# A change to a kernel

A Trainium2 kernel in Tile for eight cores. Each change is traced through the code before it is run; then its result is given, and at the end why.

## The reference

~~~python
import jax, jax.numpy as jnp
from jax import lax
import numpy as np
D_MODEL = 2048
BATCH = 1
SEQ = 256
DEPTH = 1
HEAD_DIM = 128
N_HEADS_MOBA = D_MODEL // (2 * HEAD_DIM)
N_HEADS_FOX = D_MODEL // (2 * HEAD_DIM)
MOBA_WIDTH = N_HEADS_MOBA * HEAD_DIM
FOX_WIDTH = N_HEADS_FOX * HEAD_DIM
MOBA_BLOCK = 256
MOBA_TOPK = 3
MOBA_Q_CHUNK = 64
FOX_Q_BLOCK = 128
D_FF = 4 * D_MODEL
RMS_EPS = 1e-6
IN_WIDTHS = (MOBA_WIDTH, MOBA_WIDTH, MOBA_WIDTH,
             FOX_WIDTH, FOX_WIDTH, FOX_WIDTH,
             N_HEADS_FOX,
             D_MODEL, D_MODEL)
D_IN = sum(IN_WIDTHS)
kernel_name = "moba_fox_gated_hybrid_layer"
def rms_norm(x, g):
    xf = x.astype(jnp.float32)
    y = xf * lax.rsqrt(jnp.mean(xf * xf, axis=-1, keepdims=True) + RMS_EPS)
    return (y * g.astype(jnp.float32)).astype(x.dtype)
def split_heads(t, n_heads):
    b, s, _ = t.shape
    return t.reshape(b, s, n_heads, HEAD_DIM).transpose(0, 2, 1, 3)
def merge_heads(t):
    b, h, s, d = t.shape
    return t.transpose(0, 2, 1, 3).reshape(b, s, h * d)
def to_chunks(a, c):
    a = a.reshape(a.shape[:2] + (a.shape[2] // c, c) + a.shape[3:])
    return jnp.moveaxis(a, 2, 0)
def from_chunks(a):
    a = jnp.moveaxis(a, 0, 2)
    return a.reshape(a.shape[:2] + (a.shape[2] * a.shape[3],) + a.shape[4:])
def alibi_slopes(n_heads):
    return jnp.exp2(-8.0 * jnp.arange(1, n_heads + 1, dtype=jnp.float32) / n_heads)
def moba_attention(q, k, v):
    b, h, s, d = q.shape
    s_pad = -(-s // MOBA_BLOCK) * MOBA_BLOCK
    pad = ((0, 0), (0, 0), (0, s_pad - s), (0, 0))
    q, k, v = jnp.pad(q, pad), jnp.pad(k, pad), jnp.pad(v, pad)
    nb = s_pad // MOBA_BLOCK
    n_sel = min(MOBA_TOPK, nb)
    scale = HEAD_DIM ** -0.5
    slopes = alibi_slopes(h)[None, :, None]
    kb = k.reshape(b, h, nb, MOBA_BLOCK, d)
    vb = v.reshape(b, h, nb, MOBA_BLOCK, d)
    kmean = jnp.mean(kb.astype(jnp.float32), axis=3)
    gate = jnp.einsum('bhtd,bhnd->bhtn', q.astype(jnp.float32), kmean)
    q_blk = jnp.arange(s_pad) // MOBA_BLOCK
    past = jnp.arange(nb)[None, :] < q_blk[:, None]
    gate = jnp.where(past, gate, -jnp.inf)
    top_vals, sel = lax.top_k(gate, n_sel)
    valid = jnp.isfinite(top_vals)
    bi = jnp.arange(b)[:, None, None, None]
    hi = jnp.arange(h)[None, :, None, None]
    blk_off = jnp.arange(MOBA_BLOCK)
    def chunk(args):
        ci, qc, selc, validc = args
        q_pos = ci * MOBA_Q_CHUNK + jnp.arange(MOBA_Q_CHUNK)
        own = (ci * MOBA_Q_CHUNK) // MOBA_BLOCK
        k_own = lax.dynamic_index_in_dim(kb, own, axis=2, keepdims=False)
        v_own = lax.dynamic_index_in_dim(vb, own, axis=2, keepdims=False)
        dist_own = (q_pos[:, None] - (own * MOBA_BLOCK + blk_off)[None, :])
        s_own = jnp.einsum('bhcd,bhsd->bhcs', qc, k_own).astype(jnp.float32) * scale
        s_own = s_own - slopes[..., None] * jnp.abs(dist_own).astype(jnp.float32)
        s_own = jnp.where(dist_own >= 0, s_own, -jnp.inf)
        k_sel = kb[bi, hi, selc]
        v_sel = vb[bi, hi, selc]
        s_sel = jnp.einsum('bhcd,bhcjsd->bhcjs', qc, k_sel).astype(jnp.float32) * scale
        sel_pos = selc[..., None] * MOBA_BLOCK + blk_off
        dist_sel = jnp.abs(q_pos[None, None, :, None, None] - sel_pos).astype(jnp.float32)
        s_sel = s_sel - slopes[..., None, None] * dist_sel
        s_sel = jnp.where(validc[..., None], s_sel, -jnp.inf)
        c, j = selc.shape[2], selc.shape[3]
        scores = jnp.concatenate([s_sel.reshape(b, h, c, j * MOBA_BLOCK), s_own], axis=-1)
        p = jax.nn.softmax(scores, axis=-1).astype(v.dtype)
        p_sel = p[..., :j * MOBA_BLOCK].reshape(b, h, c, j, MOBA_BLOCK)
        p_own = p[..., j * MOBA_BLOCK:]
        return (jnp.einsum('bhcjs,bhcjsd->bhcd', p_sel, v_sel)
                + jnp.einsum('bhcs,bhsd->bhcd', p_own, v_own))
    nc = s_pad // MOBA_Q_CHUNK
    out = lax.map(chunk, (jnp.arange(nc), to_chunks(q, MOBA_Q_CHUNK),
                          to_chunks(sel, MOBA_Q_CHUNK), to_chunks(valid, MOBA_Q_CHUNK)))
    return from_chunks(out)[:, :, :s]
def forgetting_attention(q, k, v, f_logit, b_forget):
    b, h, s, d = q.shape
    scale = HEAD_DIM ** -0.5
    log_f = jax.nn.log_sigmoid(f_logit.astype(jnp.float32) + b_forget.astype(jnp.float32))
    c = jnp.cumsum(log_f, axis=1).transpose(0, 2, 1)
    key_pos = jnp.arange(s)
    def chunk(args):
        ci, qc, cq = args
        sc = jnp.einsum('bhcd,bhsd->bhcs', qc, k).astype(jnp.float32) * scale
        sc = sc + cq[..., None] - c[:, :, None, :]
        q_pos = ci * FOX_Q_BLOCK + jnp.arange(FOX_Q_BLOCK)
        sc = jnp.where(q_pos[:, None] >= key_pos[None, :], sc, -jnp.inf)
        p = jax.nn.softmax(sc, axis=-1).astype(v.dtype)
        return jnp.einsum('bhcs,bhsd->bhcd', p, v)
    nc = s // FOX_Q_BLOCK
    cq = c.reshape(b, h, nc, FOX_Q_BLOCK).transpose(2, 0, 1, 3)
    out = lax.map(chunk, (jnp.arange(nc), to_chunks(q, FOX_Q_BLOCK), cq))
    return from_chunks(out)
def setup_float32(seed: int = 0) -> dict:
    key = jax.random.key(0)
    ks = jax.random.split(key, 11)
    f32 = jnp.float32
    def normal(k, shape, scale):
        return jax.random.normal(k, shape, f32) * scale
    return {
        "x": normal(ks[0], (BATCH, SEQ, D_MODEL), 1.0),
        "norm_mix_g": 1.0 + normal(ks[1], (D_MODEL,), 0.02),
        "w_in": normal(ks[2], (D_MODEL, D_IN), D_MODEL ** -0.5),
        "b_forget": 2.0 + normal(ks[3], (N_HEADS_FOX,), 0.5),
        "w_proj_a": normal(ks[4], (MOBA_WIDTH, D_MODEL), MOBA_WIDTH ** -0.5),
        "w_proj_b": normal(ks[5], (FOX_WIDTH, D_MODEL), FOX_WIDTH ** -0.5),
        "w_out": normal(ks[6], (D_MODEL, D_MODEL), D_MODEL ** -0.5),
        "norm_mlp_g": 1.0 + normal(ks[7], (D_MODEL,), 0.02),
        "w_up": normal(ks[8], (D_MODEL, D_FF), D_MODEL ** -0.5),
        "w_down": normal(ks[9], (D_FF, D_MODEL), D_FF ** -0.5),
        "norm_final_g": 1.0 + normal(ks[10], (D_MODEL,), 0.02),
    }
def reference_float32(x, norm_mix_g, w_in, b_forget, w_proj_a, w_proj_b, w_out,
              norm_mlp_g, w_up, w_down, norm_final_g):
    split_idx = list(np.cumsum(IN_WIDTHS)[:-1])
    for _ in range(DEPTH):
        hn = rms_norm(x, norm_mix_g)
        z = hn @ w_in
        q_a, k_a, v_a, q_b, k_b, v_b, f_logit, g_a, g_b = jnp.split(z, split_idx, axis=-1)
        a = moba_attention(split_heads(q_a, N_HEADS_MOBA), split_heads(k_a, N_HEADS_MOBA),
                           split_heads(v_a, N_HEADS_MOBA))
        bfx = forgetting_attention(split_heads(q_b, N_HEADS_FOX), split_heads(k_b, N_HEADS_FOX),
                                   split_heads(v_b, N_HEADS_FOX), f_logit, b_forget)
        a = merge_heads(a) @ w_proj_a
        bfx = merge_heads(bfx) @ w_proj_b
        merged = jax.nn.sigmoid(g_a) * a + jax.nn.sigmoid(g_b) * bfx
        x = x + merged @ w_out
        hm = rms_norm(x, norm_mlp_g)
        x = x + jnp.square(jax.nn.relu(hm @ w_up)) @ w_down
    return rms_norm(x, norm_final_g)
_drawn_inputs = setup_float32
def setup_float32(seed=0):
    import zlib
    import numpy as np
    out = dict(_drawn_inputs(seed))
    spreads = {}
    factors = {'norm_mix_g': 5.752, 'norm_mlp_g': 3.209, 'norm_final_g': 2.87}
    for name, (base, spread) in spreads.items():
        noise = np.random.default_rng([zlib.crc32(name.encode()), seed]).standard_normal(out[name].shape)
        drawn = base * np.exp(spread * noise) if base else spread * noise
        out[name] = __import__('jax').numpy.asarray(drawn.astype(out[name].dtype))
    for name, factor in factors.items():
        out[name] = (out[name] * factor).astype(out[name].dtype)
    return out
def setup_inputs():
    return {k: jnp.asarray(v).astype(jnp.bfloat16) for k, v in setup_float32(0).items()}
def reference(**inputs):
    out = reference_float32(**{k: v.astype(jnp.float32) for k, v in inputs.items()})
    return jax.tree.map(lambda v: v.astype(jnp.bfloat16), out)
~~~

## The kernel

This version passes the check below. Parts that the changes do not touch are left out, as marked.

~~~python
import contextlib
import numpy as np
import ml_dtypes
from concourse import mybir, bass
BF = mybir.dt.bfloat16
F32 = mybir.dt.float32
F32R = mybir.dt.float32r
ALU = mybir.AluOpType
ACT = mybir.ActivationFunctionType
AX = mybir.AxisListType
D = 2048
KT = 16
EPS = 1e-6
SCALE = 128.0 ** -0.5
NEG = -1e30
ALL = ("core_a", "core_b", "hbm")
def input_shard_spec():
    return {
        "w_proj_a": (None, ALL),
        "w_proj_b": (None, ALL),
        "w_out": (None, ALL),
        "norm_mlp_g": (ALL,),
        "w_up": (None, ALL),
        "w_down": (ALL, None),
    }
def _consts():
    bf = ml_dtypes.bfloat16
    pick = np.eye(8).astype(bf)
    par = np.zeros((8, 4), np.float32)
    for c in range(8):
        if c < 4:
            par[c, 0] = 2.0 ** -(2 * c + 1)
            par[c, 1] = 2.0 ** -(2 * c + 2)
        else:
            par[c, 2] = -1.0
            par[c, 3] = -1.0
    return pick, par.astype(bf)
def kernel(tc, ins, outs):
    nc = tc.nc
    x = ins["x"]
    w_in = ins["w_in"]
    out = outs[0]
    pick_np, par_np = _consts()
    pick_d = nc.inline_tensor(pick_np, name="c_pick")
    par_d = nc.inline_tensor(par_np, name="c_par")
    V, S, T = nc.vector, nc.scalar, nc.tensor
    with (
        tc.sbuf_pool(name="w", bufs=1) as wp,
        tc.sbuf_pool(name="act", bufs=1) as ap,
        tc.sbuf_pool(name="tmp", bufs=2) as tp,
        tc.psum_pool(name="ps", bufs=8) as pp,
        tc.manual_schedule(engines={mybir.EngineType.PE, mybir.EngineType.DVE, mybir.EngineType.Activation, mybir.EngineType.SP}),
    ):
        def bank(name):
            return pp.tile([128, 512], F32, name=name, tag="ps")
        queued = []
        held = {}
        def wait_for(inst, name, why):
            tc.add_manual_dep(inst, name, mybir.DependencyInfo(mybir.DependencyClass.Sync, mybir.DependencyReason.DATA), reason=why)
        def mark(name, i):
            for inst in held.get(name, ()):
                wait_for(inst, i.ins.name, "exchange first")
        def load(dst, src, after=None, small=False):
            i = nc.sync.dma_start(out=dst, in_=src, allow_slow_non_contiguous=True)
            if small:
                return
            depth = 7 if len(queued) < 18 else 4
            if len(queued) >= depth:
                wait_for(i.ins, queued[-depth].name, "bounded load queue")
            if after:
                held.setdefault(after, []).append(i.ins)
            queued.append(i.ins)
        early = ap.tile([128, 384], BF, name="early")
        ones = ap.tile([128, 128], BF, name="ones")
        identr = ap.tile([128, 128], F32R, name="identr")
        pick = ap.tile([128, 8], BF, name="pick")
        par = ap.tile([128, 6], F32, name="par")
        prow = ap.tile([128, 6], BF, name="prow")
        gst = ap.tile([128, 128], BF, name="gst")
        g_my = ap.tile([128, 128], BF, name="g_my")
        g_mlp = ap.tile([128, 128], BF, name="g_mlp")
        g3 = ap.tile([128, 256], BF, name="g3")
        g3d = ap.tile([128, 8, 16], BF, name="g3d")
        x_sb = ap.tile([128, 2, D // 2], BF, name="x_sb")
        x_my = ap.tile([128, 256], BF, name="x_my")
        x_own = ap.tile([128, 2, 256], BF, name="x_own")
        xT = ap.tile([128, 8, 256], BF, name="xT")
        xm_src = ap.tile([128, 274], BF, name="xm_src")
        xm_all = ap.tile([128, 8, 274], BF, name="xm_all")
        wq = wp.tile([128, KT, 770], BF, name="wq", tag="wA")
        wg = wp.tile([128, KT, 2, 256], BF, name="wg", tag="wB")
        wpa = wp.tile([128, 8, 256], BF, name="wpa")
        wpb = wp.tile([128, 8, 256], BF, name="wpb")
        wo = wp.tile([128, KT, 256], BF, name="wo")
        wu = wp.tile([128, KT, 1024], BF, name="wu")
        ident = early[:, 0:128]
        tri = early[:, 128:256]
        mask = early[:, 256:384]
        P = nc.gpsimd
# ... lines 100 to 109 left out
        warm = ap.tile([128, 256], BF, name="warm")
        V.memset(warm[:], 1.0)
        epsb = ap.tile([128, 1], F32, name="epsb")
        V.memset(epsb[:], EPS)
        pid_dve = nc.vector.partition_id()
        w3 = w_in[:, :].rearrange("(k p) n -> p k n", p=128)
        xv = x[0, :, :].rearrange("(h p) d -> p h d", p=128)
        def load_x(c, halves=(0, 1)):
            hs = slice(halves[0], halves[-1] + 1)
            load(x_sb[:, hs, c * 512:(c + 1) * 512], xv[:, hs, c * 512:(c + 1) * 512], small=len(halves) == 1)
        def load_w(c, js, after=None):
            ks = slice(4 * c, 4 * c + 4)
            for j in js:
                load(wq[:, ks, j * 256:(j + 1) * 256], w3[:, ks, bass.ds(qoff + j * 1024, 256)], after)
# ... lines 124 to 131 left out
        pid_sp = nc.sync.partition_id()
# ... lines 133 to 165 left out
        wdA = wp.tile([128, 6, D], BF, name="wdA", tag="wA")
        wdB = wp.tile([128, 2, D], BF, name="wdB", tag="wB")
        wd = [wdA[:, f, :] for f in range(6)] + [wdB[:, f, :] for f in range(2)]
        for n in range(4):
            ns = slice(n * 512, n * 512 + 512)
            for c in range(0, 6, 2):
                load(wdA[:, c:c + 2, ns], wd3[:, c:c + 2, ns])
            load(wdB[:, :, ns], wd3[:, 6:8, ns])
        load(pick[:], pick_d[bass.ds(pid_sp, 1), :].broadcast_to([128, 8]), small=True)
        load(g3[:], ins["norm_final_g"][bass.ds(pid_sp * 256, 256)].unsqueeze(0).broadcast_to([128, 256]), small=True)
        load(g3d[:], ins["norm_final_g"][:].rearrange("(j c) -> j c", c=256)[:, 240:256].unsqueeze(0).broadcast_to([128, 8, 16]), small=True)
        groups = [list(range(8))]
        o_src = [ap.tile([128, 256], BF, name=f"o_src{h}") for h in range(2)]
        o_all = [ap.tile([128, 8, 256], BF, name=f"o_all{h}", tag=f"fo{h}") for h in range(2)]
        m_src = [ap.tile([128, 256], BF, name=f"m_src{h}") for h in range(2)]
        m_all = ap.tile([128, 8, 256], BF, name="m_all")
        m_half = [ap.tile([128, 8, 128], BF, name=f"m_half{t}") for t in range(2)]
        x2_src = [ap.tile([128, 256], BF, name=f"x2_src{h}") for h in range(2)]
        x2_half = [[ap.tile([128, 8, 128], BF, name=f"x2_half{h}{t}") for t in range(2)] for h in range(2)]
        xr_src = [ap.tile([128, 256], BF, name=f"xr_src{h}") for h in range(2)]
        st = ap.tile([128, 2], F32, name="st")
        st_all = ap.tile([128, 8, 2], F32, name="st_all")
        rs_src0 = ap.tile([128, 8, 256], BF, name="rsh_src")
        rs_own0 = ap.tile([128, 8, 256], BF, name="rsh_own")
        widths = (128, 64, 48)
        rs_src = [ap.tile([128, 8, w], BF, name=f"rs_src{n}") for n, w in enumerate(widths)]
        rs_own = [ap.tile([128, 8, w], BF, name=f"rs_own{n}") for n, w in enumerate(widths)]
        dr_src = [ap.tile([128, 64], BF, name=f"dr_src{n}") for n in range(2)]
        dr_all = [ap.tile([128, 8, 64], BF, name=f"dr_all{n}") for n in range(2)]
        f_src = [ap.tile([128, w // 2], F32, name=f"f_src{h}") for h, w in enumerate((260, 244))]
        f_all = [ap.tile([128, 8, w // 2], F32, name=f"f_all{h}") for h, w in enumerate((260, 244))]
        fb_src = [t[:].bitcast(BF) for t in f_src]
        fb_all = [t[:].bitcast(BF) for t in f_all]
        shared1 = [xm_all] + o_all + [m_all] + m_half + x2_half[0] + x2_half[1]
        shared2 = [st_all, rs_own0] + rs_own + dr_all + f_all
        with contextlib.ExitStack() as second:
            first = contextlib.ExitStack()
            cc = first.enter_context(tc.collective(replica_groups=groups, shared_outs=[t[:] for t in shared1], sems=10))
            sem_i = [0]
            def gather(dst, src):
                s = cc.sems[sem_i[0]]
                sem_i[0] += 1
                inc = cc.remote_dma_broadcast_einops(dst, src, remote_sem=s, repeat="R p f -> S p R f")
                cc.wait_inc(s, inc, acquire=[dst])
            def a2a(dst, src):
                s = cc.sems[sem_i[0]]
                sem_i[0] += 1
                inc = cc.remote_dma_broadcast_einops(dst, src, remote_sem=s, rearrange="R p S f -> S p R f")
                cc.wait_inc(s, inc, acquire=[dst])
            wps = bank("wps")
            for _ in range(10):
                T.matmul(wps[:, 0:256], lhsT=warm[:, 0:128], rhs=warm[:], start=True, stop=True)
            gT = ap.tile([128, 16], F32, name="gT")
            def gain_cols():
                gps = bank("gps")
                gpsb = gps[:].bitcast(BF)
                T.transpose(gpsb[:, 0:16], gst[0:16, :], early[0:16, 0:16])
                V.tensor_copy(gT[:], gpsb[:, 0:16])
            xm4 = xm_all[:].rearrange("p (h r) f -> p r h f", h=2)
            def xt(kk):
                if kk < 8:
                    return xT[:, kk, :].rearrange("p (h n) -> p h n", h=2)
                a = kk % 2
                return xm4[:, (kk - 8) // 2, :, a * 128:(a + 1) * 128]
            q_ps, k_ps = bank("q_ps"), bank("k_ps")
            v_ps = [bank("v_ps0"), bank("v_ps1")]
            ss = ap.tile([128, 2, 2], F32, name="ss")
# ... lines 233 to 246 left out
            def x_squares(c):
                for h in range(2):
                    sq = tp.tile([128, 512], BF, name="sq")
                    S.activation(sq[:], x_sb[:, h, c * 512:(c + 1) * 512], ACT.Square, accum_out=ss[:, h, c:c + 1])
            def x_chunk(c):
                x_tiles(4 * c)
                x_tiles(4 * c + 2)
                x_squares(c)
            def q_mm(kk, j):
                ps = (q_ps, k_ps)[j]
                for t in range(2):
                    o = j * 256 + t * 128
                    T.matmul(ps[:, t * 256:(t + 1) * 256].rearrange("p (h n) -> p h n", h=2), lhsT=wq[:, kk, o:o + 128], rhs=xt(kk),
                             start=kk == 0 and t == 0, stop=kk == KT - 1, skip_group_check=True)
            def v_mm(kk):
                w = 256 if kk < 4 else 258
                for h in range(2):
                    T.matmul(v_ps[h][:, 0:w], lhsT=xt(kk)[:, h, :], rhs=wq[:, kk, 512:512 + w],
                             start=kk == 0, stop=kk == KT - 1, skip_group_check=True)
            def f_mm(kk):
                for h in range(2):
                    T.matmul(v_ps[h][:, 256:258], lhsT=xt(kk)[:, h, :], rhs=wq[:, kk, 768:770],
                             start=False, stop=False, skip_group_check=True)
            def q_chunk(c):
                for j in range(2):
                    for i in range(4):
                        q_mm(4 * c + i, j)
                        if c == 2 and j == 0:
                            f_mm(i)
            def v_chunk(c):
                for kk in range(4 * c, 4 * c + 4):
                    v_mm(kk)
            ssm = ap.tile([128, 1], F32, name="ssm")
            gown = ap.tile([128, 2], F32, name="gown")
            gT2 = ap.tile([128, 2], F32, name="gT2")
            x_tiles(0)
            x_tiles(2)
            for j in range(2):
                for kk in range(4):
                    q_mm(kk, j)
                if j == 0:
# ... lines 288 to 295 left out
                    sqm = tp.tile([128, 256], BF, name="sqm")
# ... lines 297 to 304 left out
            rstd = ap.tile([128, 2], F32, name="rstd")
            sst = ap.tile([128, 2], F32, name="sst")
            ssr = ap.tile([128, 2], F32, name="ssr")
# ... lines 308 to 315 left out
            rq = ap.tile([128, 2], F32, name="rq")
            rqr = ap.tile([128, 2], F32R, name="rqr")
# ... lines 318 to 333 left out
            rbc = ap.tile([128, 256], F32, name="rbc")
# ... lines 335 to 340 left out
            tg = [[ap.tile([128, 256], F32, name=f"tg{h}{j}") for j in range(2)] for h in range(2)]
# ... lines 342 to 352 left out
            def fill(n):
                for _ in range(n):
                    next(steps, None)
            def gate_out(j, h):
                V.tensor_tensor(tg[h][j][:].rearrange("p (a b) -> p a b", b=128), g_ps[j, h][:, 0:256].rearrange("p (a b) -> p a b", b=128),
                                rbc[:, h * 128:(h + 1) * 128].unsqueeze(1).broadcast_to([128, 2, 128]), ALU.mult)
                S.activation(tg[h][j][:], tg[h][j][:], ACT.Tanh, scale=0.5 / SCALE ** 0.5)
            q4 = q_ps[:].rearrange("p (t h n) -> p t h n", t=2, h=2)
            k4 = k_ps[:].rearrange("p (t h n) -> p t h n", t=2, h=2)
            qT = ap.tile([128, 2, 2, 128], F32R, name="qT")
            kT = ap.tile([128, 2, 2, 128], F32R, name="kT")
            z = ap.tile([128, 2, 2], F32, name="z")
            za = ap.tile([128, 2, 2], F32, name="za")
            lt = ap.tile([128, 2, 2], F32, name="lt")
            lf = ap.tile([128, 2, 2], BF, name="lf")
            vt = ap.tile([128, 2, 256], BF, name="vt")
# ... lines 369 to 382 left out
            pr = [ap.tile([128, 2, 256], BF, name=f"pr{h}") for h in range(2)]
            pT = [ap.tile([128, 2, 2, 128], BF, name=f"pT{h}") for h in range(2)]
            def bcast(t, h, hd):
                return t[:, h, hd:hd + 1].broadcast_to([128, 128])
# ... lines 387 to 389 left out
            nb0 = ap.tile([128, 2, 128], F32, name="nb0")
            nb1 = ap.tile([128, 2, 256], F32, name="nb1")
            def decays():
                for b in range(2):
                    for hd in range(2):
                        T.matmul(c4[:, b, hd, :], lhsT=bcast(lf, b, hd), rhs=tri, start=True, stop=True)
            def bias0():
                V.tensor_tensor(nb0[:], c4[:, 0, :, :], mask2, ALU.add)
                S.activation(nb1[:, :, 0:128], c4[:, 0, :, :], ACT.Copy)
            def bias1():
                for hd in range(2):
                    V.scalar_tensor_tensor(nb1[:, hd, 128:256], c4[:, 1, hd, :], nb1[:, hd, 127:128], mask, ALU.add, ALU.add)
            def scores(h):
                n = 128 * (h + 1)
                for hd in range(2):
                    T.matmul(s3[h][:, hd, 0:n], lhsT=qT[:, hd, h, :], rhs=kT[:, hd, 0:h + 1, :].rearrange("p a b -> p (a b)"),
                             start=True, stop=True)
            def softmax(h):
                n = 128 * (h + 1)
                lg = tp.tile([128, 2, 256], F32, name="lg")
                mx = tp.tile([128, 2], F32, name="mx")
                sm = tp.tile([128, 2], F32, name="sm")
# ... lines 412 to 416 left out
            def normalize(h, sm):
                n = 128 * (h + 1)
                V.reciprocal(sm[:], sm[:])
                for hd in range(2):
                    V.tensor_scalar(pr[h][:, hd, 0:n], pr[h][:, hd, 0:n], sm[:, hd:hd + 1], 0.5, ALU.mult, ALU.mult)
# ... lines 422 to 432 left out
            def pv(h):
                o_ps = bank("o_ps")
                for hd in range(2):
                    for j in range(h + 1):
                        T.matmul(o_ps[:, hd * 128:(hd + 1) * 128], lhsT=vt[:, j, hd * 128:(hd + 1) * 128], rhs=pT[h][:, hd, j, :],
                                 start=j == 0, stop=j == h)
                mark(f"o_src{h}", V.tensor_copy(o_src[h][:], o_ps[:, 0:256]))
                gather(o_all[h][:], o_src[h][:])
            def proj(h):
                p_ps = [[bank(f"p_ps{ab}{t}") for t in range(2)] for ab in range(2)]
                o4 = o_all[h][:].rearrange("p r (a b) -> p (r a) b", b=128)
                tt = [tp.tile([128, 256], F32, name=f"tt{ab}") for ab in range(2)]
# ... lines 445 to 489 left out
            x2r = [ap.tile([128, 2, 128], BF, name=f"x2r{h}") for h in range(2)]
# ... lines 491 to 507 left out
            def own_rows(h):
                xt_ps = bank("xt_ps")
                xtb = xt_ps[:].bitcast(BF)
                for t in range(2):
                    T.transpose(xtb[:, t * 128:(t + 1) * 128], x2r[h][:, t, :], ident)
                V.tensor_copy(xr_src[h][:], xtb[:, 0:256])
                sq = tp.tile([128, 256], BF, name="sq3")
                S.activation(sq[:], xr_src[h][:], ACT.Square, accum_out=st[:, h:h + 1])
            u = [ap.tile([128, 8, 128], BF, name=f"u{h}") for h in range(2)]
            h_ps = {}
            def up(fq, h, k0=0, k1=KT):
                if k0 == 0:
                    h_ps[fq, h] = bank("h_ps")
                ps = h_ps[fq, h]
                for i in range(k0, k1):
                    a, r = i // 8, i % 8
                    for f in range(2):
                        ff = fq * 2 + f
                        T.matmul(ps[:, f * 128:(f + 1) * 128], lhsT=wu[:, 2 * r + a, ff * 128:(ff + 1) * 128],
                                 rhs=x2_half[h][a][:, r, :],
                                 start=i == 0 and f == 0, stop=i == KT - 1, skip_group_check=True)
                if k1 == KT:
                    hr = tp.tile([128, 256], BF, name="hr")
                    S.activation(hr[:], ps[:, 0:256], ACT.Relu)
                    V.tensor_tensor(u[h][:, fq * 2:fq * 2 + 2, :].rearrange("p a b -> p (a b)"), hr[:], hr[:], ALU.mult)
            up(0, 0)
            first.close()
            cc = second.enter_context(tc.collective(replica_groups=groups, shared_outs=[t[:] for t in shared2], sems=11))
# ... lines 536 to 539 left out
            for fq in range(1, 4):
                for h in range(2):
                    up(fq, h)
                if fq == 1:
                    gather(st_all[:], st[:])
            xq = [ap.tile([128, 256], (F32, BF)[h], name=f"xq{h}") for h in range(2)]
            xqd = ap.tile([128, 8, 16], BF, name="xqd")
            eq = ap.tile([128, 2], F32, name="eq")
            def own_scale():
                qs = tp.tile([128, 2], F32, name="qs")
                q = tp.tile([128, 2], F32, name="q")
                V.tensor_reduce(qs[:], st_all[:].rearrange("p r h -> p h r"), axis=AX.X, op=ALU.add)
                V.tensor_scalar(q[:], qs[:], 1.0 / D, EPS, ALU.mult, ALU.add)
                V.scalar_tensor_tensor(eq[:], q[:], EPS, q[:], ALU.mult, ALU.mult)
                for h in range(2):
                    V.tensor_scalar_mul(xq[h][:], xr_src[h][:], q[:, h:h + 1])
            def own_direct():
                V.tensor_tensor(xqd[:], xq[1][:, 240:256].unsqueeze(1).broadcast_to([128, 8, 16]),
                                pick[:].unsqueeze(2).broadcast_to([128, 8, 16]), ALU.mult)
            wd4 = [w.rearrange("p (j c) -> p j c", c=256) for w in wd]
            started = []
            def start_down():
                d_ps = bank("d_ps")
                for ff in range(2):
                    T.matmul(d_ps[:], lhsT=u[1][:, ff, :], rhs=wd4[ff][:, :, 0:64], start=ff == 0, stop=False)
                started.append(d_ps)
            def down0(n, mid=None):
                d_ps = bank("d_ps")
                for ff in range(8):
                    T.matmul(d_ps[:], lhsT=u[0][:, ff, :], rhs=wd[ff][:, n * 512:(n + 1) * 512], start=ff == 0, stop=ff == 7)
                    if mid and ff == 5:
                        mid()
                dst = rs_src0[:, 2 * n:2 * n + 2, :].rearrange("p j c -> p (j c)")
                if n % 2:
                    S.activation(dst, d_ps[:], ACT.Copy)
                else:
                    V.tensor_copy(dst, d_ps[:])
                if n == 3:
                    a2a(rs_own0[:], rs_src0[:])
            def down1(c0, c1, j0=0, j1=8):
                nj, w = j1 - j0, c1 - c0
                d_ps = started.pop() if c0 == 0 else bank("d_ps")
                ps = d_ps[:, 0:nj * w]
                for ff in range(2 if c0 == 0 else 0, 8):
                    T.matmul(ps, lhsT=u[1][:, ff, :], rhs=wd4[ff][:, j0:j1, c0:c1], start=ff == 0, stop=ff == 7)
                return ps
            def evac(n, o, w, ps):
                S.activation(rs_src[n][:, :, o:o + w], ps.rearrange("p (j c) -> p j c", c=w), ACT.Copy)
            def direct(i):
                ps = down1(240, 256, 4 * i, 4 * i + 4)
                V.tensor_tensor(dr_src[i][:], ps, xqd[:, 4 * i:4 * i + 4, :].rearrange("p j c -> p (j c)"), ALU.add)
                gather(dr_all[i][:], dr_src[i][:])
            def tree(h, own, cs, fs, zi):
                w = own.shape[2]
                a4 = tp.tile([128, 4, w], BF, name="a4")
                a2 = tp.tile([128, 2, w], BF, name="a2")
                y = tp.tile([128, w], F32, name="y0")
                V.tensor_tensor(a4[:], own[:, 0:4, :], own[:, 4:8, :], ALU.add)
                V.tensor_tensor(a2[:], a4[:, 0:2, :], a4[:, 2:4, :], ALU.add)
                V.tensor_tensor(y[:], a2[:, 0, :], xq[h][:, cs], ALU.add)
                V.tensor_tensor(y[:], y[:], a2[:, 1, :], ALU.add)
                pack(h, y[:], cs, fs, zi)
            def pack(h, y, cs, fs, zi):
                sq = tp.tile([128, 128], BF, name="sq4")
                S.activation(sq[:, 0:cs.stop - cs.start], y, ACT.Square, accum_out=f_src[h][:, zi:zi + 1])
                V.tensor_tensor(fb_src[h][:, fs], y, g3[:, cs], ALU.mult)
            def sum_senders(ps, own):
                for r in range(8):
                    T.matmul(ps, lhsT=ident, rhs=own[:, r, :], start=r == 0, stop=r == 7)
            def inv_rms(z, bias):
                r3 = tp.tile([128, 1], F32, name="r3")
                S.activation(r3[:], z, ACT.Ln, scale=1.0 / D, bias=bias)
                S.activation(r3[:], r3[:], ACT.Exp, scale=-0.5)
                return r3
            ov = [out[0, h * 128:(h + 1) * 128, :].rearrange("p (j c) -> p j c", c=256) for h in range(2)]
            for n in range(4):
                down0(n, mid=start_down if n == 3 else None)
                if n == 0:
                    own_scale()
            evac(0, 0, 64, down1(0, 64))
            evac(0, 64, 64, down1(64, 128))
            a2a(rs_own[0][:], rs_src[0][:])
            own_direct()
            tree(0, rs_own0[:, :, 0:128], slice(0, 128), slice(0, 128), 128)
            gather(f_all[0][:, :, 0:64], f_src[0][:, 0:64])
            tree(0, rs_own0[:, :, 128:256], slice(128, 256), slice(128, 256), 129)
            gather(f_all[0][:, :, 64:130], f_src[0][:, 64:130])
            evac(1, 0, 64, down1(128, 192))
            a2a(rs_own[1][:], rs_src[1][:])
            tree(1, rs_own[0][:], slice(0, 128), slice(0, 128), 64)
            gather(f_all[1][:, :, 0:65], f_src[1][:, 0:65])
            evac(2, 0, 32, down1(192, 224))
            evac(2, 32, 16, down1(224, 240))
            a2a(rs_own[2][:], rs_src[2][:])
            direct(0)
            direct(1)
            fo = [ap.tile([128, 8, 256], BF, name=f"fo{h}", tag=f"fo{h}") for h in range(2)]
            zs = tp.tile([128, 1], F32, name="zs")
            V.tensor_reduce(zs[:], f_all[0][:, :, 128:130], axis=AX.XY, op=ALU.add)
            r3 = inv_rms(zs[:], eq[:, 0:1])
            V.tensor_scalar_mul(fo[0][:], fb_all[0][:, :, 0:256], r3[:])
            nc.sync.dma_start(out=ov[0], in_=fo[0][:])
            y_ps = bank("y_ps")
            for n, o, w in ((1, 0, 64), (2, 64, 48)):
                T.matmul(y_ps[:, o:o + w], lhsT=ident, rhs=xq[1][:, 128 + o:128 + o + w], start=True, stop=False)
                for r in range(8):
                    T.matmul(y_ps[:, o:o + w], lhsT=ident, rhs=rs_own[n][:, r, :], start=False, stop=r == 7)
            pack(1, y_ps[:, 0:112], slice(128, 240), slice(130, 242), 121)
            gather(f_all[1][:, :, 65:122], f_src[1][:, 65:122])
            yd = [bank("yd0"), bank("yd1")]
            sd = tp.tile([128, 2], F32, name="sd")
            for i in range(2):
                sum_senders(yd[i][:, 0:64], dr_all[i])
                sq = tp.tile([128, 64], BF, name="sq5")
                S.activation(sq[:], yd[i][:, 0:64], ACT.Square, accum_out=sd[:, i:i + 1])
            z3 = tp.tile([128, 3], F32, name="z3")
            V.tensor_reduce(z3[:, 0:1], f_all[1][:, :, 64:65], axis=AX.XY, op=ALU.add)
            V.tensor_reduce(z3[:, 1:2], sd[:], axis=AX.X, op=ALU.add)
            V.tensor_reduce(z3[:, 2:3], f_all[1][:, :, 121:122], axis=AX.XY, op=ALU.add)
            zt = tp.tile([128, 1], F32, name="zt")
            V.tensor_reduce(zt[:], z3[:], axis=AX.X, op=ALU.add)
            r3 = inv_rms(zt[:], eq[:, 1:2])
            for i in range(2):
                js = slice(4 * i, 4 * i + 4)
                V.scalar_tensor_tensor(fo[1][:, js, 240:256], yd[i][:, 0:64].rearrange("p (j c) -> p j c", c=16), r3[:], g3d[:, js, :],
                                       ALU.mult, ALU.mult)
                V.tensor_scalar_mul(fo[1][:, js, 128:240], fb_all[1][:, js, 130:242], r3[:])
                if i == 0:
                    V.tensor_scalar_mul(fo[1][:, js, 0:128], fb_all[1][:, js, 0:128], r3[:])
                else:
                    S.activation(fo[1][:, js, 0:128], fb_all[1][:, js, 0:128], ACT.Copy, scale=r3[:])
                (nc.sync, nc.scalar)[i].dma_start(out=ov[1][:, js, :], in_=fo[1][:, js, :])
~~~

## The check

Each version is built for the chip and then run in the instruction-level simulator with its race detector on. The run must end, and the outputs must be finite and agree with the reference within bounds. A version can fail by a data race, a semaphore race, a deadlock, NaN or inf, wrong values, a read of memory that it has not written, or a refusal by the build. The simulator fills memory that was never written with NaN and refuses most reads of bytes that still belong to an earlier tile. Tile gives a tile its slot at its first write; tiles of one tag take their slots in the order in which the code first writes them, while other ready work may be reordered; a deadlock over slots is found when the kernel is built.

## Change 1, to the kernel above

~~~diff
--- before.py
+++ after.py
@@ -25,7 +25,6 @@
     }
 def _consts():
     bf = ml_dtypes.bfloat16
-    pick = np.eye(8).astype(bf)
     par = np.zeros((8, 4), np.float32)
     for c in range(8):
         if c < 4:
@@ -34,14 +33,13 @@
         else:
             par[c, 2] = -1.0
             par[c, 3] = -1.0
-    return pick, par.astype(bf)
+    return par.astype(bf)
 def kernel(tc, ins, outs):
     nc = tc.nc
     x = ins["x"]
     w_in = ins["w_in"]
     out = outs[0]
-    pick_np, par_np = _consts()
-    pick_d = nc.inline_tensor(pick_np, name="c_pick")
+    par_np = _consts()
     par_d = nc.inline_tensor(par_np, name="c_par")
     V, S, T = nc.vector, nc.scalar, nc.tensor
     with (
@@ -73,20 +71,19 @@
         early = ap.tile([128, 384], BF, name="early")
         ones = ap.tile([128, 128], BF, name="ones")
         identr = ap.tile([128, 128], F32R, name="identr")
-        pick = ap.tile([128, 8], BF, name="pick")
         par = ap.tile([128, 6], F32, name="par")
         prow = ap.tile([128, 6], BF, name="prow")
         gst = ap.tile([128, 128], BF, name="gst")
         g_my = ap.tile([128, 128], BF, name="g_my")
         g_mlp = ap.tile([128, 128], BF, name="g_mlp")
-        g3 = ap.tile([128, 256], BF, name="g3")
-        g3d = ap.tile([128, 8, 16], BF, name="g3d")
+        g3 = ap.tile([128, 288], BF, name="g3")
+        g3d = ap.tile([128, 256], BF, name="g3d")
         x_sb = ap.tile([128, 2, D // 2], BF, name="x_sb")
         x_my = ap.tile([128, 256], BF, name="x_my")
         x_own = ap.tile([128, 2, 256], BF, name="x_own")
         xT = ap.tile([128, 8, 256], BF, name="xT")
         xm_src = ap.tile([128, 274], BF, name="xm_src")
-        xm_all = ap.tile([128, 8, 274], BF, name="xm_all")
+        xm_all = ap.tile([128, 8, 274], BF, name="xm_all", tag="xq1")
         wq = wp.tile([128, KT, 770], BF, name="wq", tag="wA")
         wg = wp.tile([128, KT, 2, 256], BF, name="wg", tag="wB")
         wpa = wp.tile([128, 8, 256], BF, name="wpa")
@@ -171,33 +168,34 @@
             for c in range(0, 6, 2):
                 load(wdA[:, c:c + 2, ns], wd3[:, c:c + 2, ns])
             load(wdB[:, :, ns], wd3[:, 6:8, ns])
-        load(pick[:], pick_d[bass.ds(pid_sp, 1), :].broadcast_to([128, 8]), small=True)
-        load(g3[:], ins["norm_final_g"][bass.ds(pid_sp * 256, 256)].unsqueeze(0).broadcast_to([128, 256]), small=True)
-        load(g3d[:], ins["norm_final_g"][:].rearrange("(j c) -> j c", c=256)[:, 240:256].unsqueeze(0).broadcast_to([128, 8, 16]), small=True)
+        gf = ins["norm_final_g"]
+        load(g3[:, 0:192].rearrange("p (n c) -> p n c", c=64),
+             gf[0:1536].rearrange("(n c) -> n c", c=512)[:, bass.ds(pid_sp * 64, 64)].unsqueeze(0).broadcast_to([128, 3, 64]), small=True)
+        load(g3[:, 192:224], gf[bass.ds(pid_sp * 32 + 1536, 32)].unsqueeze(0).broadcast_to([128, 32]), small=True)
+        load(g3[:, 224:288], gf[bass.ds(pid_sp * 64 + 1536, 64)].unsqueeze(0).broadcast_to([128, 64]), small=True)
+        load(g3d[:], gf[1792:2048].unsqueeze(0).broadcast_to([128, 256]), small=True)
         groups = [list(range(8))]
         o_src = [ap.tile([128, 256], BF, name=f"o_src{h}") for h in range(2)]
         o_all = [ap.tile([128, 8, 256], BF, name=f"o_all{h}", tag=f"fo{h}") for h in range(2)]
         m_src = [ap.tile([128, 256], BF, name=f"m_src{h}") for h in range(2)]
-        m_all = ap.tile([128, 8, 256], BF, name="m_all")
+        m_all = ap.tile([128, 8, 256], BF, name="m_all", tag="xq0")
         m_half = [ap.tile([128, 8, 128], BF, name=f"m_half{t}") for t in range(2)]
         x2_src = [ap.tile([128, 256], BF, name=f"x2_src{h}") for h in range(2)]
         x2_half = [[ap.tile([128, 8, 128], BF, name=f"x2_half{h}{t}") for t in range(2)] for h in range(2)]
         xr_src = [ap.tile([128, 256], BF, name=f"xr_src{h}") for h in range(2)]
         st = ap.tile([128, 2], F32, name="st")
         st_all = ap.tile([128, 8, 2], F32, name="st_all")
-        rs_src0 = ap.tile([128, 8, 256], BF, name="rsh_src")
-        rs_own0 = ap.tile([128, 8, 256], BF, name="rsh_own")
-        widths = (128, 64, 48)
+        widths = (192, 64, 64, 64, 64, 32)
         rs_src = [ap.tile([128, 8, w], BF, name=f"rs_src{n}") for n, w in enumerate(widths)]
         rs_own = [ap.tile([128, 8, w], BF, name=f"rs_own{n}") for n, w in enumerate(widths)]
-        dr_src = [ap.tile([128, 64], BF, name=f"dr_src{n}") for n in range(2)]
-        dr_all = [ap.tile([128, 8, 64], BF, name=f"dr_all{n}") for n in range(2)]
-        f_src = [ap.tile([128, w // 2], F32, name=f"f_src{h}") for h, w in enumerate((260, 244))]
-        f_all = [ap.tile([128, 8, w // 2], F32, name=f"f_all{h}") for h, w in enumerate((260, 244))]
+        dr_src = [ap.tile([128, 128], BF, name=f"dr_src{n}") for n in range(2)]
+        dr_all = [ap.tile([128, 8, 128], BF, name=f"dr_all{n}") for n in range(2)]
+        f_src = [ap.tile([128, w], F32, name=f"f_src{h}") for h, w in enumerate((130, 115))]
+        f_all = [ap.tile([128, 8, w], F32, name=f"f_all{h}") for h, w in enumerate((130, 115))]
         fb_src = [t[:].bitcast(BF) for t in f_src]
         fb_all = [t[:].bitcast(BF) for t in f_all]
         shared1 = [xm_all] + o_all + [m_all] + m_half + x2_half[0] + x2_half[1]
-        shared2 = [st_all, rs_own0] + rs_own + dr_all + f_all
+        shared2 = [st_all] + rs_own + dr_all + f_all
         with contextlib.ExitStack() as second:
             first = contextlib.ExitStack()
             cc = first.enter_context(tc.collective(replica_groups=groups, shared_outs=[t[:] for t in shared1], sems=10))
@@ -532,7 +530,7 @@
                     V.tensor_tensor(u[h][:, fq * 2:fq * 2 + 2, :].rearrange("p a b -> p (a b)"), hr[:], hr[:], ALU.mult)
             up(0, 0)
             first.close()
-            cc = second.enter_context(tc.collective(replica_groups=groups, shared_outs=[t[:] for t in shared2], sems=11))
+            cc = second.enter_context(tc.collective(replica_groups=groups, shared_outs=[t[:] for t in shared2], sems=14))
             sem_i[0] = 0
             up(0, 1)
             own_rows(0)
@@ -542,9 +540,10 @@
                     up(fq, h)
                 if fq == 1:
                     gather(st_all[:], st[:])
-            xq = [ap.tile([128, 256], (F32, BF)[h], name=f"xq{h}") for h in range(2)]
-            xqd = ap.tile([128, 8, 16], BF, name="xqd")
+            xq = [ap.tile([128, 2048 + (0, 144)[h]], BF, name=f"xq{h}", tag=f"xq{h}") for h in range(2)]
             eq = ap.tile([128, 2], F32, name="eq")
+            for h in range(2):
+                V.memset(xq[h][:, 0:2048], 0.0)
             def own_scale():
                 qs = tp.tile([128, 2], F32, name="qs")
                 q = tp.tile([128, 2], F32, name="q")
@@ -552,120 +551,109 @@
                 V.tensor_scalar(q[:], qs[:], 1.0 / D, EPS, ALU.mult, ALU.add)
                 V.scalar_tensor_tensor(eq[:], q[:], EPS, q[:], ALU.mult, ALU.mult)
                 for h in range(2):
-                    V.tensor_scalar_mul(xq[h][:], xr_src[h][:], q[:, h:h + 1])
-            def own_direct():
-                V.tensor_tensor(xqd[:], xq[1][:, 240:256].unsqueeze(1).broadcast_to([128, 8, 16]),
-                                pick[:].unsqueeze(2).broadcast_to([128, 8, 16]), ALU.mult)
-            wd4 = [w.rearrange("p (j c) -> p j c", c=256) for w in wd]
+                    V.tensor_scalar_mul(xq[h][:, bass.ds(pid_dve * 256, 256)], xr_src[h][:], q[:, h:h + 1])
             started = []
+            def down(h, c0, w, mid=None):
+                d_ps = started.pop() if (h, c0) == (1, 0) else bank("d_ps")
+                for ff in range(2 if (h, c0) == (1, 0) else 0, 8):
+                    T.matmul(d_ps[:, 0:w], lhsT=u[h][:, ff, :], rhs=wd[ff][:, c0:c0 + w], start=ff == 0, stop=ff == 7)
+                    if mid and ff == 5:
+                        mid()
+                return d_ps[:, 0:w]
             def start_down():
                 d_ps = bank("d_ps")
                 for ff in range(2):
-                    T.matmul(d_ps[:], lhsT=u[1][:, ff, :], rhs=wd4[ff][:, :, 0:64], start=ff == 0, stop=False)
+                    T.matmul(d_ps[:], lhsT=u[1][:, ff, :], rhs=wd[ff][:, 0:512], start=ff == 0, stop=False)
                 started.append(d_ps)
-            def down0(n, mid=None):
-                d_ps = bank("d_ps")
-                for ff in range(8):
-                    T.matmul(d_ps[:], lhsT=u[0][:, ff, :], rhs=wd[ff][:, n * 512:(n + 1) * 512], start=ff == 0, stop=ff == 7)
-                    if mid and ff == 5:
-                        mid()
-                dst = rs_src0[:, 2 * n:2 * n + 2, :].rearrange("p j c -> p (j c)")
-                if n % 2:
-                    S.activation(dst, d_ps[:], ACT.Copy)
-                else:
-                    V.tensor_copy(dst, d_ps[:])
-                if n == 3:
-                    a2a(rs_own0[:], rs_src0[:])
-            def down1(c0, c1, j0=0, j1=8):
-                nj, w = j1 - j0, c1 - c0
-                d_ps = started.pop() if c0 == 0 else bank("d_ps")
-                ps = d_ps[:, 0:nj * w]
-                for ff in range(2 if c0 == 0 else 0, 8):
-                    T.matmul(ps, lhsT=u[1][:, ff, :], rhs=wd4[ff][:, j0:j1, c0:c1], start=ff == 0, stop=ff == 7)
-                return ps
-            def evac(n, o, w, ps):
-                S.activation(rs_src[n][:, :, o:o + w], ps.rearrange("p (j c) -> p j c", c=w), ACT.Copy)
-            def direct(i):
-                ps = down1(240, 256, 4 * i, 4 * i + 4)
-                V.tensor_tensor(dr_src[i][:], ps, xqd[:, 4 * i:4 * i + 4, :].rearrange("p j c -> p (j c)"), ALU.add)
-                gather(dr_all[i][:], dr_src[i][:])
-            def tree(h, own, cs, fs, zi):
-                w = own.shape[2]
-                a4 = tp.tile([128, 4, w], BF, name="a4")
-                a2 = tp.tile([128, 2, w], BF, name="a2")
-                y = tp.tile([128, w], F32, name="y0")
-                V.tensor_tensor(a4[:], own[:, 0:4, :], own[:, 4:8, :], ALU.add)
-                V.tensor_tensor(a2[:], a4[:, 0:2, :], a4[:, 2:4, :], ALU.add)
-                V.tensor_tensor(y[:], a2[:, 0, :], xq[h][:, cs], ALU.add)
-                V.tensor_tensor(y[:], y[:], a2[:, 1, :], ALU.add)
-                pack(h, y[:], cs, fs, zi)
-            def pack(h, y, cs, fs, zi):
-                sq = tp.tile([128, 128], BF, name="sq4")
-                S.activation(sq[:, 0:cs.stop - cs.start], y, ACT.Square, accum_out=f_src[h][:, zi:zi + 1])
-                V.tensor_tensor(fb_src[h][:, fs], y, g3[:, cs], ALU.mult)
-            def sum_senders(ps, own):
-                for r in range(8):
-                    T.matmul(ps, lhsT=ident, rhs=own[:, r, :], start=r == 0, stop=r == 7)
+            def evac(h, c0, w, ps, dst):
+                xs = xq[h][:, c0:c0 + w]
+                if len(dst.shape) == 3:
+                    ps, xs = (t.rearrange("p (j c) -> p j c", j=8) for t in (ps, xs))
+                V.tensor_tensor(dst, ps, xs, ALU.add)
+            def deal(i):
+                a2a(rs_own[i][:], rs_src[i][:])
+            def tree(i, h, g0, f0, zi):
+                w = widths[i]
+                own = rs_own[i]
+                a4 = tp.tile([128, 4, 192], BF, name="a4")
+                a2 = tp.tile([128, 2, 192], BF, name="a2")
+                y = tp.tile([128, 192], F32, name="y0")
+                V.tensor_tensor(a4[:, :, 0:w], own[:, 0:4, :], own[:, 4:8, :], ALU.add)
+                V.tensor_tensor(a2[:, :, 0:w], a4[:, 0:2, 0:w], a4[:, 2:4, 0:w], ALU.add)
+                V.tensor_tensor(y[:, 0:w], a2[:, 0, 0:w], a2[:, 1, 0:w], ALU.add)
+                pack(h, y[:, 0:w], w, g0, f0, zi)
+            def pack(h, y, w, g0, f0, zi):
+                sq = tp.tile([128, 192], BF, name="sq4")
+                S.activation(sq[:, 0:w], y, ACT.Square, accum_out=f_src[h][:, zi:zi + 1])
+                V.tensor_tensor(fb_src[h][:, f0:f0 + w], y, g3[:, g0:g0 + w], ALU.mult)
+            def spread(h, a, b):
+                gather(f_all[h][:, :, a:b], f_src[h][:, a:b])
             def inv_rms(z, bias):
                 r3 = tp.tile([128, 1], F32, name="r3")
                 S.activation(r3[:], z, ACT.Ln, scale=1.0 / D, bias=bias)
                 S.activation(r3[:], r3[:], ACT.Exp, scale=-0.5)
                 return r3
-            ov = [out[0, h * 128:(h + 1) * 128, :].rearrange("p (j c) -> p j c", c=256) for h in range(2)]
-            for n in range(4):
-                down0(n, mid=start_down if n == 3 else None)
+            for n in range(3):
+                evac(0, n * 512, 512, down(0, n * 512, 512), rs_src[0][:, :, n * 64:n * 64 + 64])
                 if n == 0:
                     own_scale()
-            evac(0, 0, 64, down1(0, 64))
-            evac(0, 64, 64, down1(64, 128))
-            a2a(rs_own[0][:], rs_src[0][:])
-            own_direct()
-            tree(0, rs_own0[:, :, 0:128], slice(0, 128), slice(0, 128), 128)
-            gather(f_all[0][:, :, 0:64], f_src[0][:, 0:64])
-            tree(0, rs_own0[:, :, 128:256], slice(128, 256), slice(128, 256), 129)
-            gather(f_all[0][:, :, 64:130], f_src[0][:, 64:130])
-            evac(1, 0, 64, down1(128, 192))
-            a2a(rs_own[1][:], rs_src[1][:])
-            tree(1, rs_own[0][:], slice(0, 128), slice(0, 128), 64)
-            gather(f_all[1][:, :, 0:65], f_src[1][:, 0:65])
-            evac(2, 0, 32, down1(192, 224))
-            evac(2, 32, 16, down1(224, 240))
-            a2a(rs_own[2][:], rs_src[2][:])
-            direct(0)
-            direct(1)
-            fo = [ap.tile([128, 8, 256], BF, name=f"fo{h}", tag=f"fo{h}") for h in range(2)]
-            zs = tp.tile([128, 1], F32, name="zs")
-            V.tensor_reduce(zs[:], f_all[0][:, :, 128:130], axis=AX.XY, op=ALU.add)
-            r3 = inv_rms(zs[:], eq[:, 0:1])
-            V.tensor_scalar_mul(fo[0][:], fb_all[0][:, :, 0:256], r3[:])
-            nc.sync.dma_start(out=ov[0], in_=fo[0][:])
+            deal(0)
+            evac(0, 1536, 512, down(0, 1536, 512, start_down), rs_src[1][:])
+            deal(1)
+            tree(0, 0, 0, 0, 96)
+            spread(0, 0, 97)
+            evac(1, 0, 512, down(1, 0, 512), rs_src[2][:])
+            deal(2)
+            tree(1, 0, 224, 194, 129)
+            spread(0, 97, 130)
+            evac(1, 512, 512, down(1, 512, 512), rs_src[3][:])
+            deal(3)
+            tree(2, 1, 0, 0, 64)
+            fo = [ap.tile([128, D], BF, name=f"fo{h}", tag=f"fo{h}") for h in range(2)]
+            fo4 = [t[:].rearrange("p (n r c) -> p r n c", n=4, r=8) for t in fo]
+            zs = tp.tile([128, 2], F32, name="zs")
+            V.tensor_reduce(zs[:, 0:1], f_all[0][:, :, 96:97], axis=AX.XY, op=ALU.add)
+            V.tensor_reduce(zs[:, 1:2], f_all[0][:, :, 129:130], axis=AX.XY, op=ALU.add)
+            zt = tp.tile([128, 1], F32, name="zt")
+            V.tensor_reduce(zt[:], zs[:], axis=AX.X, op=ALU.add)
+            r3 = inv_rms(zt[:], eq[:, 0:1])
+            S.activation(fo4[0][:, :, 0:3, :], fb_all[0][:, :, 0:192].rearrange("p r (n c) -> p r n c", c=64), ACT.Copy, scale=r3[:])
+            S.activation(fo4[0][:, :, 3, :], fb_all[0][:, :, 194:258], ACT.Copy, scale=r3[:])
+            nc.sync.dma_start(out=out[0, 0:128, :], in_=fo[0][:])
+            tree(3, 1, 64, 64, 65)
+            spread(1, 0, 66)
+            evac(1, 1024, 512, down(1, 1024, 512), rs_src[4][:])
+            deal(4)
+            evac(1, 1536, 256, down(1, 1536, 256), rs_src[5][:])
+            deal(5)
+            for i in range(2):
+                c0 = 1792 + i * 128
+                evac(1, c0, 128, down(1, c0, 128), dr_src[i][:])
+                gather(dr_all[i][:], dr_src[i][:])
+            def sum_senders(ps, own):
+                for r in range(8):
+                    T.matmul(ps, lhsT=ident, rhs=own[:, r, :], start=r == 0, stop=r == 7)
             y_ps = bank("y_ps")
-            for n, o, w in ((1, 0, 64), (2, 64, 48)):
-                T.matmul(y_ps[:, o:o + w], lhsT=ident, rhs=xq[1][:, 128 + o:128 + o + w], start=True, stop=False)
-                for r in range(8):
-                    T.matmul(y_ps[:, o:o + w], lhsT=ident, rhs=rs_own[n][:, r, :], start=False, stop=r == 7)
-            pack(1, y_ps[:, 0:112], slice(128, 240), slice(130, 242), 121)
-            gather(f_all[1][:, :, 65:122], f_src[1][:, 65:122])
+            sum_senders(y_ps[:, 0:64], rs_own[4])
+            sum_senders(y_ps[:, 64:96], rs_own[5])
+            pack(1, y_ps[:, 0:96], 96, 128, 132, 114)
+            spread(1, 66, 115)
             yd = [bank("yd0"), bank("yd1")]
-            sd = tp.tile([128, 2], F32, name="sd")
+            z4 = tp.tile([128, 4], F32, name="z4")
             for i in range(2):
-                sum_senders(yd[i][:, 0:64], dr_all[i])
-                sq = tp.tile([128, 64], BF, name="sq5")
-                S.activation(sq[:], yd[i][:, 0:64], ACT.Square, accum_out=sd[:, i:i + 1])
-            z3 = tp.tile([128, 3], F32, name="z3")
-            V.tensor_reduce(z3[:, 0:1], f_all[1][:, :, 64:65], axis=AX.XY, op=ALU.add)
-            V.tensor_reduce(z3[:, 1:2], sd[:], axis=AX.X, op=ALU.add)
-            V.tensor_reduce(z3[:, 2:3], f_all[1][:, :, 121:122], axis=AX.XY, op=ALU.add)
+                sum_senders(yd[i][:, 0:128], dr_all[i])
+                sq = tp.tile([128, 128], BF, name="sq5")
+                S.activation(sq[:], yd[i][:, 0:128], ACT.Square, accum_out=z4[:, i:i + 1])
+            V.tensor_reduce(z4[:, 2:3], f_all[1][:, :, 64:66], axis=AX.XY, op=ALU.add)
+            V.tensor_reduce(z4[:, 3:4], f_all[1][:, :, 114:115], axis=AX.XY, op=ALU.add)
             zt = tp.tile([128, 1], F32, name="zt")
-            V.tensor_reduce(zt[:], z3[:], axis=AX.X, op=ALU.add)
+            V.tensor_reduce(zt[:], z4[:], axis=AX.X, op=ALU.add)
             r3 = inv_rms(zt[:], eq[:, 1:2])
+            V.tensor_scalar_mul(fo4[1][:, :, 0:2, :], fb_all[1][:, :, 0:128].rearrange("p r (n c) -> p r n c", c=64), r3[:])
+            nc.sync.dma_start(out=out[0, 128:256, 0:1024], in_=fo[1][:, 0:1024])
+            S.activation(fo4[1][:, :, 2, :], fb_all[1][:, :, 132:196], ACT.Copy, scale=r3[:])
+            V.tensor_scalar_mul(fo[1][:, 1536:1792].rearrange("p (r c) -> p r c", r=8), fb_all[1][:, :, 196:228], r3[:])
             for i in range(2):
-                js = slice(4 * i, 4 * i + 4)
-                V.scalar_tensor_tensor(fo[1][:, js, 240:256], yd[i][:, 0:64].rearrange("p (j c) -> p j c", c=16), r3[:], g3d[:, js, :],
-                                       ALU.mult, ALU.mult)
-                V.tensor_scalar_mul(fo[1][:, js, 128:240], fb_all[1][:, js, 130:242], r3[:])
-                if i == 0:
-                    V.tensor_scalar_mul(fo[1][:, js, 0:128], fb_all[1][:, js, 0:128], r3[:])
-                else:
-                    S.activation(fo[1][:, js, 0:128], fb_all[1][:, js, 0:128], ACT.Copy, scale=r3[:])
-                (nc.sync, nc.scalar)[i].dma_start(out=ov[1][:, js, :], in_=fo[1][:, js, :])
+                cs = slice(1792 + i * 128, 1920 + i * 128)
+                V.scalar_tensor_tensor(fo[1][:, cs], yd[i][:, 0:128], r3[:], g3d[:, i * 128:i * 128 + 128], ALU.mult, ALU.mult)
+            nc.scalar.dma_start(out=out[0, 128:256, 1024:2048], in_=fo[1][:, 1024:2048])
~~~

### Trace

1. The diff, hunk by hunk.
 - `_consts` and `kernel`: the `pick` table and its inline tensor go.
 - Tiles: `g3` grows to 288 columns and `g3d` becomes [128, 256]. `xm_all` takes tag `xq1`.
 - Loads: three gain pieces go into `g3` and a contiguous tail into `g3d`.
 - Exchange buffers: `m_all` takes tag `xq0`, there are six `rs_src`/`rs_own` pairs, and `dr_*` and `f_*` are resized. `shared2` follows.
 - Second collective: `sems=14`.
 - `xq[h]` becomes a full-width bf16 tile, zeroed by `V.memset`. `own_scale` writes 256 columns of it at `pid_dve * 256`.
 - The tail is rewritten: `down`, `evac` (which adds `xq`), `deal`, `tree`, `pack`, `spread`, and new output layouts.

2. Removed `pick`. Its printed consumers were the load and `own_direct`, both deleted. `xqd` and `wd4` are likewise gone from every printed new line.

3. Gain loads. For pid 0, `gf[0:1536]` viewed as 3 rows of 512 gives columns 0:64 of each row; for pid 7 it gives 448:512, within 512. The 32-wide piece starts at 1536 and ends at 7*32+1536+32 = 1792. The 64-wide piece ends at 7*64+1536+64 = 2048. The destinations 0:192, 192:224 and 224:288 tile `g3` exactly. All 288 columns are written before `pack` reads them.

4. Tags. `m_all` has 8*256*2 = 4096 bytes and `xq[0]` has 2048*2 = 4096. `xm_all` has 8*274*2 = 4384 and `xq[1]` has 2192*2 = 4384. Does a reader of the old tile outlive the `V.memset`? `xm_all` feeds the input matmuls through `xm4`, and `m_all` belongs to the first collective. Both are consumed on the way to `x2`, whereas the memsets stand after every `up(fq, h)`. The last reader of `m_all` is in omitted lines, but a tile release depends on all its accessors, so the memset's first write waits for it. The first collective is also closed by `first.close()` before that.

5. Semaphores. The new users are: `st_all` 1, `deal` 6 (0 to 5), `spread` 4 and `dr_all` 2, making 13. Indices 0 to 12 fit under 14. The old tail used 1 + 1 + 3 + 4 + 2 = 11, matching its constant. One semaphore now stays unused, and no wait refers to it. Every exchange of this collective has its own semaphore, so the increments of two of its exchanges cannot meet one wait.

6. Space. `rs_src0` and `rs_own0` free 8192 bytes. The old `widths` summed to 240 and the new to 480, so the pairs grow from 7680 to 15360. The net is -512. The `dr` pairs grow by 2*(128+1024) = 2304 bytes, the old `xq` frees 1536 and the scratch tiles grow by roughly 2 KiB. The growth is small.

7. Row-half 0 layout. Core r is dealt columns n*512 + r*64 + c. `rs_src[0][:, :, n*64:n*64+64]` is [128, 8, 64], and `evac` views the 512 PSUM columns as j=8, c=64. `tree(0, 0, 0, 0, 96)` writes bf16 0:192 and fp32 word 96, which is bf16 192:194. `spread(0, 0, 97)` covers both. `tree(1, 0, 224, 194, 129)` writes bf16 194:258, fp32 words 97:129, and word 129; `spread(0, 97, 130)` sends them. The reads 0:192, 194:258, 96 and 129 agree.

8. Row-half 1 layout. Trees 2 and 3 fill bf16 0:128 and words 64, 65, sent as 0:66. `pack(1, ..., 96, 128, 132, 114)` fills bf16 132:228, which is words 66:114, plus word 114, sent as 66:115. Gains 128:192 and 192:224 match n=2 and the 32-wide piece. The output writes cover 0:1024, 1024:1536, 1536:1792 and 1792:2048.

9. PSUM. `y_ps` holds two sequential groups on disjoint columns, 0:64 and 64:96. The Trainium skill says that a starting matmul clears the written-bits of the whole bank but not the data. The first group is complete by then, so its sums survive. `start_down` opens its group with ff 0 and 1 in its own bank, and `down(1, 0, 512)` pops that bank and continues with ff 2 to 7. `evac` gives VectorE one PSUM input and one SBUF input, which is within the limit of one PSUM tensor input.

10. The residual. Each core's `xq[h]` must be zero except in its own 256 columns, which hold `xr_src[h] * q`. The sum over eight senders then contains the residual once. Which instruction reads each span, and is it after `own_scale`? The loop is:
 `evac(0, n * 512, 512, down(0, n * 512, 512), rs_src[0][:, :, n * 64:n * 64 + 64])`
 `if n == 0: own_scale()`
 Trip n=0: `down(0, 0, 512)` is traced, then `evac` issues `V.tensor_tensor(dst, ps, xs, ALU.add)` with `xs = xq[0][:, 0:512]`. At that point the only writer of `xq[0]` is `V.memset(xq[h][:, 0:2048], 0.0)`. Then `own_scale` runs and writes columns `pid_dve * 256` to +256.
 Trips n=1 and n=2 read `xq[0][:, 512:1024]` and 1024:1536 after `own_scale`, so they are right. The last, n=3, reads 1536:2048, also right. All `xq[1]` reads come later still.

11. Who is affected in trip 0? Core 0 owns columns 0:256 and core 1 owns 256:512. Both add zeros there, and the other cores add zeros by design. So the eight-sender sum for rows 0:128, columns 0:512 holds only the MLP product, with no `q * x2`.

12. Does anything restore it? The old `tree` added `xq[h][:, cs]` on the receiving side, long after `own_scale`, so the old position after `down0(0)` was harmless. The new `tree` adds only `a2[:, 0]` and `a2[:, 1]`. `pack` adds nothing. Could scheduling move `own_scale` ahead? Both instructions are on VectorE, and the later write of `xq[0]` is a write after a read of the same tile. That dependency fixes the order as written: the zeros are read first.

13. Is it a race or an unwritten read instead? The memset has written all 2048 columns, and the dependency orders the write after the read. The result is deterministic and finite.

14. Size. In the reference the final norm acts on `x + jnp.square(...) @ w_down`. With the `norm_mlp_g` factor 3.209, the pre-activation variance is near 10 and the MLP term has a standard deviation near 12. The lost term is the mixed `x`, of order one to several. That is an error of around ten percent or more of the values over 128 * 512 elements, one eighth of the output. The rows' sum of squares, and so their `r3`, shifts slightly too.

15. Weighing. The layouts, semaphores, tags and PSUM groups close. The residual missing from rows 0:128, columns 0:512 is certain on every schedule. The forecast is finite but wrong values; the only doubt is the width of the bounds.

Verdict before the run: it gives wrong values (chance of passing: 5 in 100).

### Result

The version gave wrong values.

~~~text
AssertionError: relative error 1.392710e-01 > 2e-2
assert 0.1392710496138815 < 0.02
~~~

## Trying a fix

Steps 10 to 12 found this fault: in trip n=0 the `evac` adds the zeros of `xq[0]` before `own_scale()` fills them. The message's relative error 1.392710e-01 against 2e-2 fits a residual missing from one eighth of the output. A repair must put `own_scale()` ahead of that first `evac`.

~~~diff
--- before.py
+++ after.py
@@ -595,7 +595,8 @@
                 return r3
             for n in range(3):
-                evac(0, n * 512, 512, down(0, n * 512, 512), rs_src[0][:, :, n * 64:n * 64 + 64])
+                ps = down(0, n * 512, 512)
                 if n == 0:
                     own_scale()
+                evac(0, n * 512, 512, ps, rs_src[0][:, :, n * 64:n * 64 + 64])
             deal(0)
             evac(0, 1536, 512, down(0, 1536, 512, start_down), rs_src[1][:])
~~~

With `own_scale()` between `down` and `evac`, the first `tensor_tensor` on VectorE reads `xq[0]` after its write, so cores 0 and 1 add their residual too. `own_scale` needs only `st_all` and `xr_src`, both issued earlier, so no wait cycle arises, and no tile, bank or semaphore is added. What remains is a second fault hidden behind the first, in a layout or in the bf16 residual's rounding; the recounted layouts close, so that risk is small. Chance of passing: 92 in 100.

The patched version passed the check.

The run confirms that the order of `own_scale()` and the first `evac` was the whole failure; the patched version was not run on a chip. The patch cures the fault. It keeps `own_scale()` whole, so its write of `xq[1]`, which the first `evac` does not read, now stands before that `evac` too. It gives up no part of the change, only the start of the first `evac` before `own_scale()`. That `xr_src[1]` is written earlier rests on left-out lines.

## Why change 1 failed

The deciding rule comes from the code: a tile read sees only the writes that stand before it; the memset makes that read legal, and the dependency orders the later write after it, so neither the unwritten check nor the race check objects. Before the change the same call position was harmless because every read of `xq` stood after the loop; for rows 0:128 it was `tree`, on the receiver. The same order of instructions would give the wrong values on a chip too (not run).

The trace in hindsight. The forecast was right, and steps 10 to 12 decided it. The counts hold on recounting: 1 + 6 + 4 + 2 = 13 semaphores under 14, widths 240 against 480, net -512 bytes. Step 4 rested on left-out lines for the last reader of `m_all`; step 14's size was an estimate, and the run bears out that it lies well above the bound. The patched version keeps the tags, gain loads, layouts, semaphores and PSUM groups, so what steps 3 to 9 conclude for them is settled for the simulator. No second fault showed.

To carry over. When a change moves an added term from the receiver to the sender, check that each first read of the operand stands after the call that fills it; a memset before it hides a late fill from the unwritten-memory check, and the race check is silent because Tile's dependency orders the late fill after the read.
